# A change to a kernel

A Trainium2 kernel in Tile for eight cores. Each change is traced through the code before it is run; then its result is given, and at the end why.

## The inputs

From the reference program:

~~~python
D_MODEL = 1024
BATCH = 1
SEQ = 512
DEPTH = 1
DEC_BATCH = 1
DEC_SEQ = 512
PAST_LEN = 128
GRID_W = 64
QBLK = 128
D_PLE = 256
EPS = 1e-6
H_A = 4
DH_A = 64
W_A = H_A * 2 * DH_A
H_B = 8
KV_B = 2
REP_B = H_B // KV_B
DH_B = 64
W_B = H_B * DH_B
ROPE_THETA = 10000.0
H_C = 8
DH_C = 64
W_C = H_C * DH_C
NA_ROWS = 8
NA_COLS = 16
T5_BUCKETS = 32
T5_MAX_DIST = 128
IN_SIZES = (
    2 * H_A * DH_A, 2 * H_A * DH_A, W_A, W_A,
    W_B, KV_B * DH_B, KV_B * DH_B, W_B,
    W_C, W_C, W_C, W_C,
    3 * D_MODEL,
)
IN_W = sum(IN_SIZES)
kernel_name = "hybrid_diff_gqa_natten_encoder"
_drawn_inputs = setup_float32
def setup_float32(seed: int = 0) -> dict:
    key = jax.random.key(0)
    ks = jax.random.split(key, 20)
    f32 = jnp.float32
    def nrm(k, shape, scale):
        return jax.random.normal(k, shape, f32) * scale
    return {
        "x_prompt": nrm(ks[0], (BATCH, SEQ, D_MODEL), 1.0),
        "x_sample": nrm(ks[1], (DEC_BATCH, DEC_SEQ, D_MODEL), 1.0),
        "p_prompt": nrm(ks[2], (DEPTH, BATCH, SEQ, D_PLE), 1.0),
        "p_sample": nrm(ks[3], (DEPTH, DEC_BATCH, DEC_SEQ, D_PLE), 1.0),
        "t5_table": nrm(ks[4], (T5_BUCKETS, 2 * H_A), 0.2),
        "pre_norm_g": 1.0 + nrm(ks[5], (DEPTH, D_MODEL), 0.1),
        "w_in": nrm(ks[6], (DEPTH, D_MODEL, IN_W), D_MODEL ** -0.5),
        "lambda_qk": nrm(ks[7], (DEPTH, 4, DH_A), 0.1),
        "subln_g": 1.0 + nrm(ks[8], (DEPTH, 2 * DH_A), 0.1),
        "q_norm_g": 1.0 + nrm(ks[9], (DEPTH, DH_B), 0.1),
        "k_norm_g": 1.0 + nrm(ks[10], (DEPTH, DH_B), 0.1),
        "na_rpb": nrm(ks[11], (DEPTH, H_C, 2 * NA_ROWS - 1, 2 * NA_COLS - 1), 0.2),
        "w_branch_a": nrm(ks[12], (DEPTH, W_A, D_MODEL), W_A ** -0.5),
        "w_branch_b": nrm(ks[13], (DEPTH, W_B, D_MODEL), W_B ** -0.5),
        "w_branch_c": nrm(ks[14], (DEPTH, W_C, D_MODEL), W_C ** -0.5),
        "w_out": nrm(ks[15], (DEPTH, D_MODEL, D_MODEL), D_MODEL ** -0.5),
        "post_norm_g": 1.0 + nrm(ks[16], (DEPTH, D_MODEL), 0.1),
        "w_ple_proj": nrm(ks[17], (DEPTH, D_PLE, D_MODEL), D_PLE ** -0.5),
        "w_ple_gate": nrm(ks[18], (DEPTH, D_MODEL, D_MODEL), D_MODEL ** -0.5),
    }
def setup_float32(seed=0):
    import zlib
    import numpy as np
    out = dict(_drawn_inputs(seed))
    spreads = {}
    factors = {'q_norm_g': 8.0, 'k_norm_g': 8.0, 'na_rpb': 3.795}
    for name, (base, spread) in spreads.items():
        noise = np.random.default_rng([zlib.crc32(name.encode()), seed]).standard_normal(out[name].shape)
        drawn = base * np.exp(spread * noise) if base else spread * noise
        out[name] = __import__('jax').numpy.asarray(drawn.astype(out[name].dtype))
    for name, factor in factors.items():
        out[name] = (out[name] * factor).astype(out[name].dtype)
    return out
def setup_inputs():
    return {k: jnp.asarray(v).astype(jnp.bfloat16) for k, v in setup_float32(0).items()}
~~~

## The kernel

This version passes the check below.

~~~python
import math
import contextlib
import numpy as np
import concourse.bass as bass
from concourse import mybir
from concourse.kernels.custom_comms.operand import DstId, remote_transfer
from concourse.libnrt import PhysicalAddress, get_dma_mask_from_physical, logical_to_physical_core_id
BF = mybir.dt.bfloat16
F32 = mybir.dt.float32
ACTF = mybir.ActivationFunctionType
ALU = mybir.AluOpType
AX = mybir.AxisListType
GROUPS = [list(range(8))]
ENGINES = {
    mybir.EngineType.SP, mybir.EngineType.Pool, mybir.EngineType.PE, mybir.EngineType.DVE, mybir.EngineType.Activation,
}
EPS = 1e-6
NEG = -1e30
def input_shard_spec():
    return {}
def _t5_onehot():
    rel = np.arange(-511, 512)
    nb, max_exact = 16, 8
    ret = np.where(rel > 0, nb, 0)
    n = np.abs(rel)
    nf = np.maximum(n, 1).astype(np.float32)
    large = max_exact + (
        np.log(nf / np.float32(max_exact)) / np.float32(math.log(128 / max_exact)) * np.float32(nb - max_exact)
    ).astype(np.int32)
    large = np.minimum(large, nb - 1)
    bucket = ret + np.where(n < max_exact, n, large)
    oh = np.zeros((32, 1024), np.float32)
    oh[bucket, np.arange(1023)] = 1.0
    return oh
def _rope():
    t = np.arange(512)
    row, col = (t // 64).astype(np.float32), (t % 64).astype(np.float32)
    inv = np.float32(10000.0) ** (-np.arange(16, dtype=np.float32) / np.float32(16))
    ang = np.stack([row[:, None] * inv, col[:, None] * inv], axis=1)
    ang = np.stack([ang, ang], axis=2)
    cos, sin = np.cos(ang), np.sin(ang).copy()
    sin[:, :, 0, :] *= -1.0
    return cos.reshape(512, 64), sin.reshape(512, 64)
LINES = 8
def _route_to_rank0(arm):
    rank = arm.logical % 8
    node = arm.node_id_4 & 1
    first = arm.logical - rank
    target = logical_to_physical_core_id(first, node, trn_type="TRN2")
    legal = get_dma_mask_from_physical(arm.pa.phys, target)
    use = [e for e in range(16) if legal >> e & 1][-LINES:]
    assert len(use) == LINES and target // 8 == arm.pa.phys // 8
    return rank, PhysicalAddress.from_phys(target), sum(1 << e for e in use)
def _np_bf16(a):
    return np.asarray(a).astype(mybir.dt.np(BF))
def kernel(tc, ins, outs):
    nc = tc.nc
    xp, xs = ins["x_prompt"], ins["x_sample"]
    w_in = ins["w_in"]
    pid = nc.partition_id()
    s = pid % 2
    j = pid // 2
    kvg = pid // 4
    ident_d = nc.inline_tensor(_np_bf16(np.eye(128)), name="c_ident")
    oh_d = nc.inline_tensor(_np_bf16(_t5_onehot()), name="c_onehot")
    cos, sin = _rope()
    rope_np = np.stack([cos, sin], axis=1).reshape(4, 128, 2, 64).transpose(1, 2, 0, 3)
    rope_d = nc.inline_tensor(np.ascontiguousarray(rope_np.astype(np.float32)), name="c_rope")
    qc = np.arange(64)
    sc = np.clip(qc - 8, 0, 48)
    ok = (qc[None, :] >= sc[:, None]) & (qc[None, :] < sc[:, None] + 16)
    cm = np.where(ok, 0.0, NEG)[::-1]
    cmask_d = nc.inline_tensor(_np_bf16(np.concatenate([cm, cm], 0)), name="c_cmask")
    scr_a = nc.dram_tensor("scr_a", [2, 1024], BF)
    scr_c = nc.dram_tensor("scr_c", [2, 576], BF)
    zpad_d = nc.inline_tensor(_np_bf16(np.zeros((2, 48))), name="c_zpad")
    zpad2_d = nc.inline_tensor(_np_bf16(np.zeros((2, 63))), name="c_zpad2")
    with (
        tc.sbuf_pool(name="cst", bufs=1) as cp,
        tc.sbuf_pool(name="wrk", bufs=2) as wk,
        tc.psum_pool(name="ps", bufs=2) as ps,
    ):
        warm = cp.tile([128, 1], F32, name="warm")
        nc.vector.memset(warm[:], 0.0)
        nc.scalar.activation(warm[:], warm[:], ACTF.Exp)
        ident = cp.tile([128, 128], BF, name="ident")
        nc.scalar.dma_start(out=ident[:], in_=ident_d[:, :])
        xt = cp.tile([128, 4, 1024], BF, name="xt", tag="s0")
        x_parts = [slice(0, 1), slice(1, 2), slice(2, 4)]
        x_loads = [[], []]
        for r in x_parts:
            for loads, src, cond in zip(x_loads, (xp, xs), (s == 0, s != 0)):
                loads.append(
                    nc.sync.dma_start(
                        out=xt[:, r, :],
                        in_=src[0, r.start * 128:r.stop * 128, :].rearrange("(a p) d -> p a d", p=128), cond=cond,
                    ).ins
                )
        for first, second in zip(*x_loads):
            tc.declare_no_dep(second, first, reason="only one of the two runs")
        def reads_x(ins, rb):
            for loads in x_loads:
                tc.add_manual_dep(
                    ins, loads[min(rb, 2)].name,
                    mybir.DependencyInfo(mybir.DependencyClass.Sync, mybir.DependencyReason.DATA),
                )
        t5t = cp.tile([32, 2], BF, name="t5t")
        oh = cp.tile([32, 1024], BF, name="oh", tag="thg")
        preg = cp.tile([128, 8], BF, name="preg")
        gq = cp.tile([128, 4, 64], BF, name="gq")
        rope = cp.tile([128, 2, 4, 64], F32, name="rope", tag="mT")
        cmask = cp.tile([128, 64], BF, name="cmask")
        lam_in = cp.tile([128, 4, 64], BF, name="lam_in")
        sgc = cp.tile([128, 1], BF, name="sgc")
        fb = cp.tile([128, 2, 16, 64], BF, name="fb")
        v = cp.tile([128, 4, 5, 66], BF, name="v")
        identf = cp.tile([128, 128], F32, name="identf")
        nhalf = cp.tile([128, 16], F32, name="nhalf")
        preg32 = cp.tile([128, 8], F32, name="preg32")
        prow = cp.tile([8, 128], BF, name="prow", tag="x1T")
        tz = cp.tile([128, 2, 896], BF, name="tz")
        relb = cp.tile([2, 1024], BF, name="relb", tag="xon")
        tcols = [j * 128, 512 + j * 128, 3328 + j * 128, 3840 + j * 128, 1536 + j * 128, 2816 + j * 128, 4864 + j * 128]
        wTall = cp.tile([128, 8, 8, 128], BF, name="wTall", tag="s1")
        wT = [wTall[:, i] for i in range(7)]
        wV = cp.tile([128, 8, 512], BF, name="wV", tag="s2")
        xo = cp.tile([128, 1024], BF, name="xo")
        po = cp.tile([128, 256], BF, name="po")
        def wslice(col, n):
            return w_in[0, :, bass.ds(col, n)].rearrange("(k p) n -> p k n", p=128)
        def ldT(i):
            nc.sync.dma_start(out=wT[i], in_=wslice(tcols[i], 128))
        def rsqrt(out, in_, n):
            nc.gpsimd.tensor_tensor(out=out, in0=in_, in1=nhalf[:, 0:n], op=ALU.pow)
        ssq = cp.tile([128, 8], F32, name="ssq")
        rx = cp.tile([128, 8], F32, name="rx")
        hT = cp.tile([128, 8, 512], BF, name="hT", tag="s3")
        def row_factor(src, i, eng):
            junk = wk.tile([128, 1024], BF, name="junk")
            if eng:
                r = nc.scalar.activation(junk[:], src, ACTF.Square, accum_out=ssq[:, i:i + 1])
            else:
                r = nc.vector.tensor_tensor_reduce(
                    out=junk[:], in0=src, in1=src, scale=1.0, scalar=0.0, op0=ALU.mult, op1=ALU.add,
                    accum_out=ssq[:, i:i + 1],
                )
            if i < 4:
                reads_x(r.ins, i)
        def rsqrt_rows(a, b):
            nc.vector.tensor_scalar(
                out=ssq[:, a:b], in0=ssq[:, a:b], scalar1=1.0 / 1024, scalar2=EPS, op0=ALU.mult, op1=ALU.add
            )
            rsqrt(rx[:, a:b], ssq[:, a:b], b - a)
        flip = [0]
        def evac(out, in_):
            flip[0] ^= 1
            if flip[0]:
                nc.scalar.copy(out=out, in_=in_)
            else:
                nc.vector.tensor_copy(out=out, in_=in_)
        def x_half(rb, kg):
            tp = ps.tile([128, 4, 128], BF, name="tp0", tag=["tp", "S", "o", "pj"][rb], bufs=2)
            for k in range(4):
                t = nc.tensor.transpose(tp[:, k, :], xt[:, rb, (kg * 4 + k) * 128:(kg * 4 + k + 1) * 128], ident[:])
                reads_x(t.ins, rb)
            return tp
        def x_out(rb, kg, tp, act):
            rows = slice(rb * 128, (rb + 1) * 128)
            if act:
                for k in range(4 * kg, 4 * kg + 4):
                    nc.scalar.activation(hT[:, k, rows], tp[:, k - 4 * kg, :], ACTF.Copy, scale=preg32[:, k:k + 1])
            else:
                nc.vector.tensor_tensor(
                    out=hT[:, kg * 4:kg * 4 + 4, rows], in0=tp[:],
                    in1=preg[:, kg * 4:kg * 4 + 4].unsqueeze(2).to_broadcast([128, 4, 128]), op=ALU.mult,
                )
        RB = cp.tile([128, 512], F32, name="RB", tag="x1T")
        bqk = cp.tile([128, 4, 192], F32, name="bqk", tag="x1")
        bk, bq = bqk[:, :, 0:64], bqk[:, :, 64:192]
        def token_proj(rb, part):
            p = ps.tile([128, 512], F32, name="pj", bufs=2)
            c = part * 256
            for k in range(8):
                nc.tensor.matmul(
                    p[:, 0:256], lhsT=hT[:, k, rb * 128:(rb + 1) * 128], rhs=wV[:, k, c:c + 256],
                    start=(k == 0), stop=(k == 7),
                )
            if part == 0:
                nc.scalar.activation(bqk[:, rb, :], p[:, 64:256], ACTF.Copy, scale=rx[:, rb:rb + 1])
                nc.scalar.activation(v[:, rb, 2, 0:64], p[:, 0:64], ACTF.Copy, scale=rx[:, rb:rb + 1])
            else:
                pv4 = p[:, 0:256].rearrange("p (g d) -> p g d", d=64)
                nc.scalar.activation(v[:, rb, 0:2, 0:64], pv4[:, 0:2], ACTF.Copy, scale=rx[:, rb:rb + 1])
                nc.vector.tensor_scalar(
                    out=v[:, rb, 3:5, 0:64], in0=pv4[:, 2:4], scalar1=rx[:, rb:rb + 1], scalar2=None, op0=ALU.mult
                )
        def projT(i):
            p = ps.tile([128, 512], F32, name="pj", bufs=2)
            for k in range(8):
                nc.tensor.matmul(p[:], lhsT=wT[i][:, k, :], rhs=hT[:, k, :], start=(k == 0), stop=(k == 7))
            return p
        def proj_halves(i, then):
            p = ps.tile([128, 512], F32, name="pj", bufs=2)
            for k in range(8):
                nc.tensor.matmul(p[:], lhsT=wT[i][:, k, :], rhs=hT[:, k, :], start=(k == 0), stop=(k == 7))
                if k == 3:
                    yield
            then(p)
            yield
        def evac_qk(p, scale, name, rev=0):
            t = cp.tile([128, 512], BF, name=name)
            o, a, r = t[:], p[:], RB[:]
            if rev:
                o, a, r = (z.rearrange("p (a b) -> p a b", b=rev) for z in (o, a, r))
                o = o[:, :, ::-1]
            nc.vector.scalar_tensor_tensor(out=o, in0=a, scalar=scale, in1=r, op0=ALU.mult, op1=ALU.mult)
            return t
        ysend = [cp.tile([128, 512], BF, name=f"ysend{b}") for b in range(3)]
        yrecv = [cp.tile([128, 8, 64], BF, name=f"yrecv{b}") for b in range(3)]
        gT = [None] * 3
        def gate(b, p):
            gx = wk.tile([128, 512], BF, name="gx")
            nc.vector.tensor_tensor(out=gx[:], in0=p[:], in1=RB[:], op=ALU.mult)
            th = wk.tile([128, 512], BF, name="th")
            nc.scalar.activation(th[:], gx[:], ACTF.Tanh, scale=0.5)
            g = cp.tile([128, 512], BF, name=f"gT{b}")
            nc.vector.scalar_tensor_tensor(out=g[:], in0=th[:], scalar=1.0, in1=gx[:], op0=ALU.add, op1=ALU.mult)
            if b == 0:
                nc.vector.tensor_scalar(out=g[:], in0=g[:], scalar1=sg4[:], scalar2=None, op0=ALU.mult)
            gT[b] = g
        with tc.manual_schedule(engines=ENGINES):
            zeros = wk.tile([128, 512], BF, name="junk2")
            nc.vector.memset(zeros[:], 0.0)
            def keep_busy(n):
                idle = ps.tile([128, 512], F32, name="idle", tag="o", bufs=2)
                for _ in range(n):
                    nc.tensor.matmul(idle[:], lhsT=zeros[:, 0:128], rhs=zeros[:], start=True, stop=True)
            keep_busy(8)
            nc.gpsimd.dma_start(out=prow[:], in_=ins["pre_norm_g"][0, :].rearrange("(k p) -> k p", p=128))
            nc.vector.memset(nhalf[:], -0.5)
            with nc.allow_non_contiguous_dma(reason="small"):
                nc.gpsimd.dma_start(out=t5t[:], in_=ins["t5_table"][:, bass.ds(j * 2, 2)])
            nc.gpsimd.dma_start(
                out=scr_c[:, 48:513],
                in_=ins["na_rpb"][0, bass.ds(j * 2, 2), :, :].rearrange("h a b -> h (a b)"),
            )
            nc.scalar.dma_start(out=scr_c[:, 0:48], in_=zpad_d[:, :])
            nc.gpsimd.dma_start(out=scr_c[:, 513:576], in_=zpad2_d[:, :])
            nc.gpsimd.tensor_copy(out=identf[:], in_=ident[:])
            for a in range(2):
                nc.gpsimd.memset(fb[:, :, 15 * a:15 * a + 1, :], 0.0)
            nc.gpsimd.memset(v[:, :, 0:2, 64:66], 1.0)
            nc.gpsimd.memset(v[:, :, 2:5, 64:66], 2.0)
            nc.sync.dma_start(out=wV[:, :, 64:128], in_=wslice(2560 + kvg * 64, 64))
            nc.sync.dma_start(out=wV[:, :, 128:256], in_=wslice(2048 + j * 128, 128))
            nc.sync.dma_start(out=wV[:, :, 0:64], in_=wslice(2688 + kvg * 64, 64))
            nc.sync.dma_start(out=gq[:, 0, :], in_=ins["q_norm_g"][0, :].partition_broadcast(128))
            nc.sync.dma_start(out=gq[:, 2, :], in_=ins["k_norm_g"][0, :].partition_broadcast(128))
            nc.sync.dma_start(out=rope[:], in_=rope_d[:, :, :, :])
            nc.sync.dma_start(out=oh[:], in_=oh_d[:, :])
            ldT(0)
            ldT(1)
            ldT(5)
            nc.sync.dma_start(out=wV[:, :, 256:384], in_=wslice(1024 + j * 128, 128))
            nc.sync.dma_start(out=wV[:, :, 384:512], in_=wslice(4352 + j * 128, 128))
            tp = ps.tile([128, 8], BF, name="tp0", tag="pj", bufs=2)
            nc.tensor.transpose(tp[:], prow[:], ident[0:8, 0:8])
            nc.vector.tensor_copy(out=preg[:], in_=tp[:])
            nc.vector.tensor_copy(out=preg32[:], in_=tp[:])
            row_factor(xt[:, 0, :], 0, False)
            for rb in range(4):
                for kg in range(2):
                    tp = x_half(rb, kg)
                    x_out(rb, kg, tp, (rb, kg) in ((0, 1), (2, 1)))
                if rb == 0:
                    row_factor(xt[:, 1, :], 1, True)
                if rb == 1:
                    keep_busy(3)
                    rsqrt_rows(0, 2)
                    gsw = gq[:].rearrange("p (i c) (a h f) -> p i c a h f", c=2, a=2, h=2)
                    for i in range(2):
                        for hh in range(2):
                            nc.gpsimd.tensor_copy(out=gsw[:, i, 1, :, hh, :], in_=gsw[:, i, 0, :, 1 - hh, :])
                    row_factor(xt[:, 2, :], 2, True)
            keep_busy(3)
            row_factor(xt[:, 3, :], 3, True)
            tabq = cp.tile([128, 2, 4, 64], F32, name="tabq", tag="wpe")
            tabk = cp.tile([128, 2, 4, 64], F32, name="tabk")
            gains = [gq[:, i, :].unsqueeze(1).to_broadcast([128, 4, 64]) for i in range(4)]
            nc.gpsimd.tensor_tensor(out=tabk[:, 1], in0=rope[:, 1], in1=gains[3], op=ALU.mult)
            rsqrt_rows(2, 4)
            for c in (1, 0):
                nc.vector.scalar_tensor_tensor(
                    out=tabq[:, c], in0=rope[:, c], scalar=0.125, in1=gains[c], op0=ALU.mult, op1=ALU.mult
                )
            nc.vector.tensor_tensor(out=tabk[:, 0], in0=rope[:, 0], in1=gains[2], op=ALU.mult)
            sqk = cp.tile([128, 4, 3], F32, name="sqk")
            rqk = cp.tile([128, 4, 3], F32, name="rqk")
            sq = cp.tile([128, 4, 192], F32, name="sq", tag="pe")
            k32 = cp.tile([128, 4, 64], F32, name="k32", tag="rpk")
            k2 = cp.tile([128, 4, 64], F32, name="k2", tag="rp2")
            q32 = cp.tile([128, 4, 2, 64], F32, name="q32", tag="wg5")
            q2 = cp.tile([128, 4, 2, 64], F32, name="q2", tag="wg4")
            kn = cp.tile([128, 4, 2, 64], BF, name="kn")
            qn = cp.tile([128, 4, 2, 2, 64], BF, name="qn", tag="yo0")
            def halves_of(ap, heads):
                return ap.rearrange("p (g h f) -> p g h f", h=2, f=16) if heads == 1 else ap.rearrange(
                    "p e (g h f) -> p e g h f", h=2, f=16
                )
            def swap_k(rb):
                xv, tv, sv = (halves_of(z, 1) for z in (bk[:, rb], k2[:, rb], tabk[:, 1, rb]))
                for hh in range(2):
                    nc.gpsimd.tensor_tensor(out=tv[:, :, hh, :], in0=xv[:, :, 1 - hh, :], in1=sv[:, :, hh, :], op=ALU.mult)
            def swap_q(rb):
                xv, tv = (halves_of(z, 2) for z in (bq[:, rb].rearrange("p (e d) -> p e d", e=2), q2[:, rb]))
                sv = halves_of(tabq[:, 1, rb], 1)
                for hh in range(2):
                    nc.vector.tensor_tensor(
                        out=tv[:, :, :, hh, :], in0=xv[:, :, :, 1 - hh, :],
                        in1=sv[:, :, hh, :].unsqueeze(1).to_broadcast([128, 2, 2, 16]), op=ALU.mult,
                    )
            for rb in range(4):
                token_proj(rb, 0)
                nc.scalar.activation(sq[:, rb, :], bqk[:, rb, :], ACTF.Square)
                swap_k(rb)
                nc.vector.reduce_sum(
                    out=sqk[:, rb, :], in_=sq[:, rb, :].rearrange("p (h d) -> p h d", d=64), axis=AX.X
                )
                swap_q(rb)
                nc.vector.tensor_tensor(
                    out=q32[:, rb], in0=bq[:, rb].rearrange("p (e d) -> p e d", e=2),
                    in1=tabq[:, 0, rb].unsqueeze(1).to_broadcast([128, 2, 64]), op=ALU.mult,
                )
                nc.vector.tensor_tensor(out=k32[:, rb], in0=bk[:, rb], in1=tabk[:, 0, rb], op=ALU.mult)
                if rb % 2:
                    sl = slice(rb - 1, rb + 1)
                    nc.vector.tensor_scalar(
                        out=sqk[:, sl], in0=sqk[:, sl], scalar1=1.0 / 64, scalar2=EPS, op0=ALU.mult, op1=ALU.add
                    )
            nc.gpsimd.tensor_tensor(out=rqk[:, :, 0], in0=sqk[:, :, 0], in1=nhalf[:, 0:4], op=ALU.pow)
            for sl in (slice(0, 2), slice(2, 4)):
                nc.gpsimd.tensor_tensor(
                    out=rqk[:, sl, 1:3], in0=sqk[:, sl, 1:3], in1=nhalf[:, 0:4].rearrange("p (a b) -> p a b", b=2), op=ALU.pow
                )
            nc.vector.tensor_tensor(out=k32[:], in0=k32[:], in1=k2[:], op=ALU.add)
            nc.vector.tensor_tensor(out=qn[:, :, :, 0, :], in0=q32[:], in1=q2[:], op=ALU.add)
            nc.vector.tensor_tensor(out=k32[:], in0=k32[:], in1=rqk[:, :, 0:1].to_broadcast([128, 4, 64]), op=ALU.mult)
            rps = ps.tile([128, 512], F32, name="o", tag="o", bufs=2)
            for rb in range(4):
                nc.tensor.matmul(
                    rps[:, rb * 128:(rb + 1) * 128], lhsT=rx[:, rb:rb + 1].to_broadcast([128, 128]), rhs=identf[:],
                    start=True, stop=True,
                )
            nc.scalar.copy(out=RB[:], in_=rps[:])
            relp = [ps.tile([2, 512], F32, name="S", bufs=2) for _ in range(2)]
            for c in range(2):
                nc.tensor.matmul(relp[c][:], lhsT=t5t[:], rhs=oh[:, c * 512:(c + 1) * 512], start=True, stop=True)
                nc.scalar.copy(out=relb[:, c * 512:(c + 1) * 512], in_=relp[c][:])
            nc.sync.dma_start(out=scr_a[:, :], in_=relb[:])
            nc.scalar.copy(out=kn[:, :, 0, :], in_=k32[:])
            nc.scalar.copy(out=qn[:, :, :, 1, :], in_=qn[:, :, :, 0, :])
            nc.vector.tensor_tensor(out=kn[:, :, 1, :], in0=k32[:], in1=kn[:, :, 0, :], op=ALU.subtract)
            pq = projT(0)
            pk = []
            akT_steps = proj_halves(1, pk.append)
            next(akT_steps)
            def tok2T(src, name, act=True):
                tp = ps.tile([128, 4, 128], BF, name="tp", bufs=2)
                for rb in range(4):
                    nc.tensor.transpose(tp[:, rb, :], src(rb), ident[:])
                t = cp.tile([128, 512], BF, name=name)
                if act:
                    nc.scalar.copy(out=t[:], in_=tp[:].rearrange("p a d -> p (a d)"))
                else:
                    nc.vector.tensor_copy(out=t[:], in_=tp[:].rearrange("p a d -> p (a d)"))
                return t
            aqT = evac_qk(pq, 0.125, "aqT", 128)
            bqT = [None] * 2
            bqT[0] = tok2T(lambda rb: qn[:, rb, 0].rearrange("p e d -> p (e d)"), "bqT0")
            bkT = tok2T(lambda rb: kn[:, rb].rearrange("p h d -> p (h d)"), "bkT")
            bqT[1] = tok2T(lambda rb: qn[:, rb, 1].rearrange("p e d -> p (e d)"), "bqT1", False)
        tc.no_sync_barrier()
        wg = [cp.tile([128, 8, 512], BF, name=f"wg{c}", tag="s0" if c == 0 else f"wg{c}") for c in range(6)]
        wb = cp.tile([128, 12, 1024], BF, name="wb")
        with tc.manual_schedule(engines={mybir.EngineType.SP, mybir.EngineType.Pool}):
            for i in (2, 3, 4):
                ldT(i)
            for h, (xx, pp) in enumerate([(xp, ins["p_prompt"]), (xs, ins["p_sample"])]):
                nc.sync.dma_start(out=xo[h * 64:(h + 1) * 64, :], in_=xx[0, bass.ds(pid * 64, 64), :])
                nc.sync.dma_start(out=po[h * 64:(h + 1) * 64, :], in_=pp[0, 0, bass.ds(pid * 64, 64), :])
            nc.sync.dma_start(out=tz[:], in_=bass.AP(scr_a, 0, [[1, 128], [1024, 2], [1, 896]]))
            nc.sync.dma_start(out=cmask[:], in_=cmask_d[:, :])
            nc.sync.dma_start(out=lam_in[:], in_=ins["lambda_qk"][0, :, :].partition_broadcast(128))
            with nc.allow_non_contiguous_dma(reason="small"):
                nc.sync.dma_start(out=sgc[:], in_=ins["subln_g"][0, :].unsqueeze(1))
            ldT(6)
            for a in range(2):
                for h in range(2):
                    nc.sync.dma_start(
                        out=fb[a * 64:(a + 1) * 64, h, a:a + 15, :],
                        in_=bass.AP(scr_c, h * 576, [[1, 64], [31, 15], [1, 64]]),
                    )
            big = []
            def load(out, in_):
                big.append(nc.sync.dma_start(out=out, in_=in_).ins)
                if len(big) > 2:
                    tc.add_manual_dep(
                        big[-1], big[-3].name,
                        mybir.DependencyInfo(mybir.DependencyClass.Sync, mybir.DependencyReason.DATA),
                    )
            for c in (1, 2, 3, 4, 5, 0):
                load(wg[c][:], w_in[0, :, 5376 + c * 512:5376 + (c + 1) * 512].rearrange("(k p) n -> p k n", p=128))
            for b in (1, 0, 2):
                load(
                    wb[:, 4 * b:4 * b + 4, :],
                    ins[f"w_branch_{'abc'[b]}"][0, :, :].rearrange("(k p) n -> p k n", p=128),
                )
            lprod = cp.tile([128, 2, 64], F32, name="lprod")
            lamv = lam_in[:].rearrange("p (a b) d -> p a b d", a=2)
            nc.gpsimd.tensor_tensor(out=lprod[:], in0=lamv[:, :, 0, :], in1=lamv[:, :, 1, :], op=ALU.mult)
            lsum = cp.tile([128, 2], F32, name="lsum")
            nc.vector.reduce_sum(out=lsum[:], in_=lprod[:], axis=AX.X)
            lexp = cp.tile([128, 2], F32, name="lexp")
            nc.scalar.activation(lexp[:], lsum[:], ACTF.Exp)
            nlam = cp.tile([128, 1], F32, name="nlam")
            nc.vector.scalar_tensor_tensor(
                out=nlam[:], in0=lexp[:, 1:2], scalar=-0.2, in1=lexp[:, 0:1], op0=ALU.add, op1=ALU.subtract
            )
            sg4 = cp.tile([128, 1], F32, name="sg4")
            nc.vector.tensor_scalar(out=sg4[:], in0=sgc[:], scalar1=0.4, scalar2=None, op0=ALU.mult)
            at = {}
            def softmax(S, bias_ap, total=None, scale=1.0):
                nmx = wk.tile([128, 1], F32, name="nmx", bufs=6)
                P = wk.tile([128, 512], BF, name="P", bufs=6)
                if bias_ap is not None:
                    t = wk.tile([128, 512], F32, name="t", tag="t", bufs=3)
                    nc.vector.tensor_tensor_reduce(
                        out=t[:], in0=S[:], in1=bias_ap, scale=-1.0, scalar=3.0e38, op0=ALU.add, op1=ALU.min,
                        accum_out=nmx[:],
                    )
                    at["exp"] = nc.scalar.activation(P[:], t[:], ACTF.Exp, bias=nmx[:], scale=-1.0, accum_out=total)
                else:
                    nc.vector.tensor_reduce(out=nmx[:], in_=S[:], axis=AX.X, op=ALU.max, negate=True)
                    nc.vector.tensor_scalar(out=nmx[:], in0=nmx[:], scalar1=scale, scalar2=None, op0=ALU.mult)
                    nc.scalar.activation(P[:], S[:], ACTF.Exp, bias=nmx[:], scale=scale)
                return P
            def transposed(P, tag="tp"):
                tp = ps.tile([128, 4, 128], BF, name="tp", tag=tag, bufs=2)
                for kb in range(4):
                    at["turn"] = nc.tensor.transpose(tp[:, kb, :], P[:, kb * 128:(kb + 1) * 128], ident[:])
                PT = wk.tile([128, 4, 128], BF, name="PT", bufs=3)
                at["PT"] = nc.vector.tensor_copy(out=PT[:], in_=tp[:])
                return PT
            def pv(PT, v, n):
                o = ps.tile([128, 512], F32, name="o", bufs=2)
                for kb in range(4):
                    at["pv"] = nc.tensor.matmul(o[:, 0:n], lhsT=PT[:, kb, :], rhs=v(kb), start=(kb == 0), stop=(kb == 3))
                return o
            def finish(b, qb, yn):
                rev = [128, 128, 64][b]
                def rows(ap):
                    ap = ap.rearrange("p (a r) -> p a r", r=rev)
                    return ap if b == 1 else ap[:, :, ::-1]
                tp = ps.tile([128, 4, 128], BF, name="tp", bufs=2)
                at["yT"] = nc.tensor.transpose(tp[:, 0, :], yn[:], ident[:])
                at["ysend"] = nc.vector.tensor_tensor(
                    out=rows(ysend[b][:, qb * 128:(qb + 1) * 128]), in0=tp[:, 0, :].rearrange("p (a r) -> p a r", r=rev),
                    in1=rows(gT[b][:, qb * 128:(qb + 1) * 128]), op=ALU.mult,
                )
            def exchange(cc, b):
                inc = cc.remote_dma_broadcast_einops(
                    yrecv[b][:], ysend[b][:], remote_sem=cc.sems[b], rearrange="R p (S r) -> S p R r", sizes={"r": 64}
                )
                cc.wait_inc(cc.sems[b], inc, acquire=[yrecv[b][:]])
            class TileA:
                def __init__(self, qb, m):
                    self.qb, self.m = qb, m
                def scores(self):
                    m, qb = self.m, self.qb
                    S = ps.tile([128, 512], F32, name="S", bufs=2)
                    i = nc.tensor.matmul(
                        S[:], lhsT=aqT[m * 64:(m + 1) * 64, qb * 128:(qb + 1) * 128], rhs=akT[m * 64:(m + 1) * 64, :],
                        start=True, stop=True,
                    )
                    off = 384 - 128 * qb
                    self.l = wk.tile([128, 1], F32, name="rl", bufs=6)
                    self.P = softmax(S, tz[:, m, off:off + 512], self.l[:])
                    heads_a[qb, m] = self
                    return i
                def turn(self):
                    if self.m == 0:
                        return
                    first = heads_a[self.qb, 0]
                    c = wk.tile([128, 1], F32, name="c")
                    nc.vector.reciprocal(out=c[:], in_=self.l[:])
                    nc.vector.scalar_tensor_tensor(
                        out=c[:], in0=c[:], scalar=first.l[:], in1=nlam[:], op0=ALU.mult, op1=ALU.mult
                    )
                    both = wk.tile([128, 512], BF, name="both")
                    nc.vector.scalar_tensor_tensor(
                        out=both[:], in0=self.P[:], scalar=c[:], in1=first.P[:], op0=ALU.mult, op1=ALU.add
                    )
                    self.PT = transposed(both)
                def values(self):
                    if self.m == 0:
                        return
                    o = pv(self.PT, lambda kb: v[:, kb, 0:2, 0:64], 128)
                    rl = wk.tile([128, 1], F32, name="rl", bufs=6)
                    nc.vector.reciprocal(out=rl[:], in_=heads_a[self.qb, 0].l[:])
                    y = wk.tile([128, 128], F32, name="y")
                    nc.scalar.activation(y[:], o[:, 0:128], ACTF.Copy, scale=rl[:])
                    ss = wk.tile([128, 1], F32, name="ss")
                    junk = wk.tile([128, 128], F32, name="junk2")
                    nc.vector.tensor_tensor_reduce(
                        out=junk[:], in0=y[:], in1=y[:], scale=1.0, scalar=0.0, op0=ALU.mult, op1=ALU.add,
                        accum_out=ss[:],
                    )
                    nc.vector.tensor_scalar(
                        out=ss[:], in0=ss[:], scalar1=1.0 / 128, scalar2=EPS, op0=ALU.mult, op1=ALU.add
                    )
                    r = wk.tile([128, 1], F32, name="r")
                    rsqrt(r[:], ss[:], 1)
                    yn = wk.tile([128, 128], BF, name="yn")
                    nc.vector.tensor_scalar(out=yn[:], in0=y[:], scalar1=r[:], scalar2=None, op0=ALU.mult)
                    return lambda: finish(0, self.qb, yn)
            class TileBC:
                def __init__(self, b, qb, h, qk, vv, bias):
                    self.a = (b, qb, h, qk, vv, bias)
                def scores(self):
                    b, qb, h, qk, vv, bias = self.a
                    S = ps.tile([128, 512], F32, name="S", bufs=2)
                    ql, kr = qk(h)
                    i = nc.tensor.matmul(S[:], lhsT=ql[:, qb * 128:(qb + 1) * 128], rhs=kr, start=True, stop=True)
                    self.P = softmax(S, bias(h, qb), scale=rqk[:, qb, 1 + h:2 + h] if b == 1 else 1.0)
                    return i
                def turn(self, last=False):
                    self.PT = transposed(self.P, "S" if last else "tp")
                def values(self):
                    b, qb, h, qk, vv, bias = self.a
                    o = pv(self.PT, lambda kb: vv(h, kb), 65)
                    if h == 0:
                        heads_bc[b, qb] = wk.tile([128, 128], BF, name="yn")
                    yn = heads_bc[b, qb]
                    rl = wk.tile([128, 1], F32, name="rl", bufs=6)
                    at["rl"] = nc.vector.reciprocal(out=rl[:], in_=o[:, 64:65])
                    nc.scalar.activation(yn[:, h * 64:(h + 1) * 64], o[:, 0:64], ACTF.Copy, scale=rl[:])
                    if h == 1:
                        return lambda: finish(b, qb, yn)
            heads_a, heads_bc, late = {}, {}, {}
            tiles = [
                TileBC(1, qb, h, lambda h: (bqT[h][:], bkT[:]), lambda h, kb: v[:, kb, 2, 0:65], lambda h, qb: None)
                for qb in range(4) for h in range(2)
            ]
            tiles += [TileA(qb, m) for qb in range(4) for m in range(2)]
            tiles += [
                TileBC(
                    2, qb, h, lambda h: (late["cqT"][h * 64:(h + 1) * 64, :], late["ckT"][h * 64:(h + 1) * 64, :]),
                    lambda h, kb: v[:, kb, 3 + h, 0:65],
                    lambda h, qb: fb[:, h, 7 - 2 * qb:15 - 2 * qb, :].rearrange("p a k -> p (a k)"),
                )
                for qb in range(4) for h in range(2)
            ]
            thg = cp.tile([128, 6, 512], BF, name="thg")
            hTo = cp.tile([128, 8, 128], BF, name="hTo")
            pT = cp.tile([128, 2, 128], BF, name="pT")
            xon = cp.tile([128, 1024], BF, name="xon", tag="xon")
            def mask_windows():
                for h in range(2):
                    nc.gpsimd.tensor_tensor(
                        out=fb[:, h], in0=fb[:, h], in1=cmask[:].unsqueeze(1).to_broadcast([128, 16, 64]), op=ALU.add
                    )
            def own_norm():
                row_factor(xo[:], 4, True)
                rsqrt_rows(4, 5)
                nc.scalar.activation(xon[:], xo[:], ACTF.Copy, scale=rx[:, 4:5])
            def own_rows():
                for kg in range(2):
                    tp = ps.tile([128, 4, 128], BF, name="tp", bufs=2)
                    for k in range(4):
                        nc.tensor.transpose(tp[:, k, :], xon[:, (kg * 4 + k) * 128:(kg * 4 + k + 1) * 128], ident[:])
                    nc.vector.tensor_tensor(
                        out=hTo[:, kg * 4:kg * 4 + 4, :], in0=tp[:],
                        in1=preg[:, kg * 4:kg * 4 + 4].unsqueeze(2).to_broadcast([128, 4, 128]), op=ALU.mult,
                    )
                tp = ps.tile([128, 4, 128], BF, name="tp", bufs=2)
                for k in range(2):
                    nc.tensor.transpose(tp[:, k, :], po[:, k * 128:(k + 1) * 128], ident[:])
                nc.vector.tensor_scalar(out=pT[:], in0=tp[:, 0:2, :], scalar1=0.5, scalar2=None, op0=ALU.mult)
            def own_gate(c):
                p = ps.tile([128, 4, 128], F32, name="pj", bufs=2)
                for i in range(4):
                    for k in range(8):
                        nc.tensor.matmul(
                            p[:, i, :], lhsT=wg[c][:, k, i * 128:(i + 1) * 128], rhs=hTo[:, k, :],
                            start=(k == 0), stop=(k == 7),
                        )
                    if i == 1:
                        yield
                with tc.issue_after(at["exp"].ins) if c == 0 else contextlib.nullcontext():
                    nc.scalar.activation(thg[:, c, :], p[:].rearrange("p a r -> p (a r)"), ACTF.Tanh, scale=0.5)
                yield
            def last_loads():
                late["wpe"] = wpe = cp.tile([128, 2, 1024], BF, name="wpe")
                load(wpe[:], ins["w_ple_proj"][0, :, :].rearrange("(k p) n -> p k n", p=128))
                late["wo"] = wo = cp.tile([128, 8, 1024], BF, name="wo", tag="s1")
                for i in range(2):
                    load(
                        wo[:, 4 * i:4 * i + 4, :],
                        ins["w_out"][0, i * 512:(i + 1) * 512, :].rearrange("(k p) n -> p k n", p=128),
                    )
                late["pgb"] = pgb = cp.tile([128, 1024], BF, name="pgb", tag="rp2")
                load(pgb[:], ins["post_norm_g"][0, :].partition_broadcast(128))
            def load_wpg(i):
                mark = wk.tile([1, 1], F32, name="mark")
                m = nc.gpsimd.memset(mark[:], 0.0).ins
                late["wpg", i] = cp.tile([128, 4, 1024], BF, name=f"wpg{i}", tag=f"s{2 + i}")
                load(
                    late["wpg", i][:],
                    ins["w_ple_gate"][0, i * 512:(i + 1) * 512, :].rearrange("(k p) n -> p k n", p=128),
                )
                tc.add_manual_dep(
                    big[-1], m.name, mybir.DependencyInfo(mybir.DependencyClass.Sync, mybir.DependencyReason.DATA)
                )
            prs = {}
            def branch_steps(b, c):
                late["p", b, c] = p = ps.tile([128, 512], F32, name="pj", bufs=2)
                for i in range(4):
                    for k in range(4):
                        at["branch"] = nc.tensor.matmul(
                            p[:, i * 128:(i + 1) * 128],
                            lhsT=wb[:, 4 * b + k, c * 512 + i * 128:c * 512 + (i + 1) * 128],
                            rhs=yrecv[b][:, 2 * k:2 * k + 2, :].rearrange("p a r -> p (a r)"),
                            start=(k == 0), stop=(k == 3),
                        )
                    if i % 2:
                        yield
            def branch_mm(b, c):
                for _ in branch_steps(b, c):
                    pass
                return late["p", b, c]
            def branch_out(b, c, p, behind=None):
                prs[b, c] = pr = wk.tile([128, 512], BF, name="pr", bufs=6)
                with tc.issue_after(behind.ins) if behind else contextlib.nullcontext():
                    nc.vector.scalar_tensor_tensor(
                        out=pr[:], in0=thg[:, 2 * b + c, :], scalar=1.0, in1=p[:], op0=ALU.add, op1=ALU.mult
                    )
            def branch(b, c):
                branch_out(b, c, branch_mm(b, c))
            def branch_sum(c):
                prs["s", c] = a2 = wk.tile([128, 512], BF, name="a2")
                nc.vector.tensor_tensor(out=a2[:], in0=prs[0, c][:], in1=prs[1, c][:], op=ALU.add)
            def once(*fs):
                for f in fs:
                    f()
                yield
            def put(name, f):
                return lambda p: late.__setitem__(name, f(p))
            gates = [proj_halves(4 + b, lambda p, b=b: gate(b, p)) for b in range(3)]
            av = [once(lambda rb=rb: token_proj(rb, 1)) for rb in range(4)]
            fill = [[av[0]]]
            cq = proj_halves(2, put("cqT", lambda p: evac_qk(p, 0.125, "cqT", 64)))
            ck = proj_halves(3, put("ckT", lambda p: evac_qk(p, 1.0, "ckT")))
            own = [own_gate(c) for c in range(6)]
            fill += [[cq, av[1]], [once(own_norm), cq], [ck, av[2]], [ck], [once(own_rows), gates[0]], [gates[0], av[3]]]
            fill += [[once(mask_windows), gates[2]]]
            fill += [[gates[2], once(last_loads)]]
            for c in (1, 2, 3, 4, 5, 0):
                fill += [[own[c]], [own[c]]]
            fill += [[], [], []]
            with tc.collective(replica_groups=GROUPS, shared_outs=[y[:] for y in yrecv], sems=3) as cc:
                ahead = [tiles[0].scores(), tiles[1].scores()]
                with tc.issue_after(ahead[1].ins):
                    next(akT_steps)
                akT = evac_qk(pk[0], 1.0, "akT")
                for _ in gates[1]:
                    pass
                tiles[0].turn()
                done = {}
                def complete(i):
                    if done.get(i):
                        done[i]()
                    for last, b in ((15, 1), (15, 0), (23, 2)):
                        if i == last:
                            exchange(cc, b)
                            if b != 1:
                                load_wpg(b // 2)
                def step(i):
                    if i % 2 == 0 and i + 2 < len(tiles):
                        for t in tiles[i + 2:i + 4]:
                            ahead.append(t.scores())
                    if i + 1 < len(tiles):
                        tiles[i + 1].turn(**({"last": True} if i >= 21 else {}))
                    complete(i - 1)
                    done[i] = tiles[i].values()
                for i in range(23):
                    step(i)
                    for g in fill[i]:
                        with tc.issue_after(ahead[min(i + 2, 23)].ins):
                            next(g)
                b0 = branch_steps(1, 0)
                with tc.issue_after(at["turn"].ins):
                    next(b0)
                with tc.issue_after(at["branch"].ins):
                    step(23)
                with tc.issue_after(at["pv"].ins):
                    next(b0)
                with tc.issue_after(at["branch"].ins):
                    done[23]()
                branch_out(1, 0, late["p", 1, 0], at["ysend"])
                with tc.issue_after(at["yT"].ins):
                    p = branch_mm(1, 1)
                branch_out(1, 1, p, at["ysend"])
                exchange(cc, 2)
                load_wpg(1)
            for c in range(2):
                branch(0, c)
                branch_sum(c)
            wo, pgb, wpe = (late[n] for n in ("wo", "pgb", "wpe"))
            wpg = [late["wpg", i] for i in range(2)]
            every = [cp.tile([128, 2, 8, 256], BF, name=f"every{c}", tag=f"wg{c + 1}") for c in range(2)]
            with tc.collective(replica_groups=GROUPS, shared_outs=[e[:] for e in every], sems=4, stream="out") as cc:
                mT = cp.tile([128, 8, 128], BF, name="mT")
                zg = cp.tile([128, 1024], BF, name="zg", tag="x1")
                x1T = cp.tile([128, 8, 128], BF, name="x1T", tag="x1T")
                halves = [slice(0, 512), slice(512, 1024)]
                for c in range(2):
                    branch(2, c)
                    nc.vector.tensor_tensor(
                        out=mT[:, 4 * c:4 * c + 4, :].rearrange("p a r -> p (a r)"), in0=prs["s", c][:], in1=prs[2, c][:],
                        op=ALU.add,
                    )
                zp = [ps.tile([128, 512], F32, name="S", bufs=2) for _ in range(2)]
                for kg in range(2):
                    for c in range(2):
                        for k in range(4 * kg, 4 * kg + 4):
                            z_at = nc.tensor.matmul(
                                zp[c][:], lhsT=mT[:, k, :], rhs=wo[:, k, halves[c]], start=(k == 0), stop=(k == 7)
                            )
                zs = cp.tile([128, 2], F32, name="zs")
                zt = cp.tile([128, 1], F32, name="zt")
                for c in range(2):
                    junk = wk.tile([128, 512], BF, name="junk3", tag="junk")
                    nc.scalar.activation(junk[:], zp[c][:], ACTF.Square, accum_out=zs[:, c:c + 1])
                    if c == 0:
                        zt_at = nc.vector.tensor_scalar(
                            out=zs[:, 0:1], in0=zs[:, 0:1], scalar1=1.0 / 1024, scalar2=4 * EPS, op0=ALU.mult, op1=ALU.add
                        )
                    else:
                        zt_at = nc.vector.scalar_tensor_tensor(
                            out=zt[:], in0=zs[:, 1:2], scalar=1.0 / 1024, in1=zs[:, 0:1], op0=ALU.mult, op1=ALU.add
                        )
                    with tc.issue_after(zt_at.ins):
                        nc.vector.tensor_tensor(out=zg[:, halves[c]], in0=zp[c][:], in1=pgb[:, halves[c]], op=ALU.mult)
                zr = cp.tile([128, 1], F32, name="zr")
                rsqrt(zr[:], zt[:], 1)
                zdiag = cp.tile([128, 128], BF, name="zdiag")
                nc.vector.tensor_scalar(out=zdiag[:], in0=ident[:], scalar1=zr[:], scalar2=None, op0=ALU.mult)
                tps = [ps.tile([128, 4, 128], F32, name="x1p", tag="tp", bufs=2) for _ in range(2)]
                pe = cp.tile([128, 1024], BF, name="pe", tag="xon")
                with tc.issue_after(z_at.ins):
                    pp = [ps.tile([128, 512], F32, name="pp", tag="pj", bufs=2) for _ in range(2)]
                    for c in range(2):
                        for k in range(2):
                            nc.tensor.matmul(
                                pp[c][:], lhsT=pT[:, k, :], rhs=wpe[:, k, halves[c]], start=(k == 0), stop=(k == 1)
                            )
                    for src, rhs, first in ((xo, ident, True), (zg, zdiag, False)):
                        for c in range(2):
                            for k in range(4):
                                nc.tensor.matmul(
                                    tps[c][:, k, :], lhsT=src[:, (c * 4 + k) * 128:(c * 4 + k + 1) * 128], rhs=rhs[:],
                                    start=(first and k == 0), stop=(k == 3 and not first),
                                )
                for c in range(2):
                    nc.scalar.copy(out=pe[:, halves[c]], in_=pp[c][:])
                nc.scalar.copy(out=x1T[:, 0:4, :], in_=tps[0][:])
                nc.vector.tensor_copy(out=x1T[:, 4:8, :], in_=tps[1][:])
                bp = [ps.tile([128, 512], F32, name="bp", tag="pj" if i < 2 else "o", bufs=2) for i in range(4)]
                for i in range(4):
                    for k in range(8):
                        nc.tensor.matmul(
                            bp[i][:, 0:256], lhsT=x1T[:, k, :], rhs=wpg[k // 4][:, k % 4, i * 256:(i + 1) * 256],
                            start=(k == 0), stop=(k == 7),
                        )
                x1pe = cp.tile([128, 1024], BF, name="x1pe", tag="wg5")
                yo = cp.tile([128, 1024], BF, name="yo")
                ths = []
                def out_gate(i):
                    ths.append(wk.tile([128, 256], BF, name="gth", tag="th"))
                    nc.scalar.activation(ths[i][:], bp[i][:, 0:256], ACTF.Tanh, scale=0.5)
                def out_row(i):
                    sl = slice(i * 256, (i + 1) * 256)
                    nc.vector.scalar_tensor_tensor(
                        out=x1pe[:, sl], in0=zg[:, sl], scalar=zr[:], in1=xo[:, sl], op0=ALU.mult, op1=ALU.add
                    )
                    nc.vector.tensor_tensor(out=x1pe[:, sl], in0=x1pe[:, sl], in1=pe[:, sl], op=ALU.add)
                def out_sum(i):
                    sl = slice(i * 256, (i + 1) * 256)
                    u = wk.tile([128, 256], BF, name="gu", tag="a2")
                    nc.vector.tensor_tensor(out=u[:], in0=ths[i][:], in1=pe[:, sl], op=ALU.mult)
                    nc.vector.tensor_tensor(out=yo[:, sl], in0=u[:], in1=x1pe[:, sl], op=ALU.add)
                for i in range(4):
                    out_row(i)
                for i in range(4):
                    out_gate(i)
                    out_sum(i)
                for si in range(2):
                    nc.scalar.dma_start(
                        out=outs[si][0, 0:64, :], in_=yo[si * 64:(si + 1) * 64, :], cond=(pid == 0),
                    )
                for arm in tc.SwitchCoreId([mybir.EngineType.Pool], n=256):
                    rank, at, mask = _route_to_rank0(arm)
                    if rank == 0:
                        cc.wait_entry_barrier(synchronizes=[e[:] for e in every])
                    for i in range(4):
                        if rank == 0:
                            cc.wait_inc(cc.sems[i], 7 * LINES, acquire=[every[i // 2][:, i % 2]])
                        else:
                            cc.remote_dma_fused([
                                remote_transfer(
                                    dst_ids=[DstId(rid=at.rid, pnc=at.pnc)], dma_engine_mask=mask,
                                    remote_sem=cc.sems[i].sem, src=yo[:, i * 256:(i + 1) * 256], dst=every[i // 2][:, i % 2, rank, :],
                                )
                            ])
                for i in range(4):
                    c, q = divmod(i, 2)
                    sl = slice(i * 256, (i + 1) * 256)
                    for si in range(2):
                        nc.sync.dma_start(
                            out=outs[si][0, 64:512, sl].rearrange("(r p) d -> p r d", p=64),
                            in_=every[c][si * 64:(si + 1) * 64, q, 1:8, :], cond=(pid == 0),
                        )
~~~

## The check

Each version is built for the chip and then run in the instruction-level simulator with its race detector on. The run must end, and the outputs must be finite and agree with the reference within bounds. A version can fail by a data race, a semaphore race, a deadlock, NaN or inf, wrong values, a read of memory that it has not written, or a refusal by the build. The simulator fills memory that was never written with NaN and refuses most reads of bytes that still belong to an earlier tile. Tile gives a tile its slot at its first write; tiles of one tag take their slots in the order in which the code first writes them, while other ready work may be reordered; a deadlock over slots is found when the kernel is built.

## Change 1, to the kernel above

~~~diff
--- before.py
+++ after.py
@@ -224,9 +224,10 @@
             th = wk.tile([128, 512], BF, name="th")
             nc.scalar.activation(th[:], gx[:], ACTF.Tanh, scale=0.5)
             g = cp.tile([128, 512], BF, name=f"gT{b}")
-            nc.vector.scalar_tensor_tensor(out=g[:], in0=th[:], scalar=1.0, in1=gx[:], op0=ALU.add, op1=ALU.mult)
+            eng = nc.vector if b == 1 else nc.gpsimd
+            eng.scalar_tensor_tensor(out=g[:], in0=th[:], scalar=1.0, in1=gx[:], op0=ALU.add, op1=ALU.mult)
             if b == 0:
-                nc.vector.tensor_scalar(out=g[:], in0=g[:], scalar1=sg4[:], scalar2=None, op0=ALU.mult)
+                eng.tensor_scalar(out=g[:], in0=g[:], scalar1=sg4[:], scalar2=None, op0=ALU.mult)
             gT[b] = g
         with tc.manual_schedule(engines=ENGINES):
             zeros = wk.tile([128, 512], BF, name="junk2")
@@ -564,11 +565,9 @@
             hTo = cp.tile([128, 8, 128], BF, name="hTo")
             pT = cp.tile([128, 2, 128], BF, name="pT")
             xon = cp.tile([128, 1024], BF, name="xon", tag="xon")
-            def mask_windows():
-                for h in range(2):
-                    nc.gpsimd.tensor_tensor(
-                        out=fb[:, h], in0=fb[:, h], in1=cmask[:].unsqueeze(1).to_broadcast([128, 16, 64]), op=ALU.add
-                    )
+            def mask_windows(i):
+                w = fb[:, i // 2, 8 * (i % 2):8 * (i % 2) + 8]
+                nc.gpsimd.tensor_tensor(out=w, in0=w, in1=cmask[:].unsqueeze(1).to_broadcast([128, 8, 64]), op=ALU.add)
             def own_norm():
                 row_factor(xo[:], 4, True)
                 rsqrt_rows(4, 5)
@@ -662,11 +661,13 @@
             ck = proj_halves(3, put("ckT", lambda p: evac_qk(p, 1.0, "ckT")))
             own = [own_gate(c) for c in range(6)]
             fill += [[cq, av[1]], [once(own_norm), cq], [ck, av[2]], [ck], [once(own_rows), gates[0]], [gates[0], av[3]]]
-            fill += [[once(mask_windows), gates[2]]]
+            fill += [[gates[2]]]
             fill += [[gates[2], once(last_loads)]]
             for c in (1, 2, 3, 4, 5, 0):
                 fill += [[own[c]], [own[c]]]
             fill += [[], [], []]
+            for i in range(4):
+                fill[4 + i].append(once(lambda i=i: mask_windows(i)))
             with tc.collective(replica_groups=GROUPS, shared_outs=[y[:] for y in yrecv], sems=3) as cc:
                 ahead = [tiles[0].scores(), tiles[1].scores()]
                 with tc.issue_after(ahead[1].ins):
~~~

### Trace

1. The diff, hunk by hunk.
   - Hunk 1, `gate`: for b = 0 and b = 2 the `scalar_tensor_tensor` writing `g` (tag `gT{b}`, [128, 512] bf16) moves from VectorE to GpSimd. For b = 0 the in-place `tensor_scalar` by `sg4[:]` moves too. b = 1 stays on VectorE.
   - Hunk 2, `mask_windows`: two adds on `fb[:, h]` ([128, 16, 64]) become a function of i that adds `cmask` to one 8-row window.
   - Hunk 3: the mask call leaves `fill[7]`; four single-use generators are appended to `fill[4]` to `fill[7]`.
   - No tile, tag, semaphore, PSUM bank or DMA is added.

2. Memory legality in hunk 1. The Trainium skill's PSUM page says GpSimd cannot access PSUM. Does a moved instruction touch PSUM? The read of `p` is `nc.vector.tensor_tensor(out=gx[:], in0=p[:], in1=RB[:], ...)`, and it stays on VectorE. The moved instruction reads `th` and `gx`, both `wk` SBUF tiles, and writes `g`, a `cp` SBUF tile. The second reads `g` and `sg4`, an SBUF [128, 1] fp32 tile, and writes `g`. All start at partition 0 and span 128 partitions. No PSUM operand reaches GpSimd.

3. Operation legality. The ops are add and mult with an immediate 1.0, then mult by a per-partition fp32 scalar. GpSimd already runs `tensor_tensor` with pow, mult and add on floats here, but no printed line runs `scalar_tensor_tensor` or `tensor_scalar` on it. The Trainium skill does not say whether GpSimd lacks either form. Neither operand shape nor dtype is unusual: bf16 in, bf16 out, equal [128, 512] patterns. A refusal by the build remains a residual possibility that no printed line establishes.

4. Ordering inside b = 0. The `tensor_scalar` reads and rewrites `g` directly after GpSimd wrote it. Can it see stale bytes? The skill's GPSIMD page warns that consecutive Pool instructions are not a barrier between cores, and that the danger is a read of partitions which a different core wrote. Here core k wrote partitions 16k to 16k+15 of `g`, and the same core reads those same partitions. Each core finishes its share of one instruction before starting the next. That closes the cross-core case, and both are ordinary tile accesses whose RAW and WAW dependencies Tile tracks.

5. Producers and consumers of `gT`. `th` comes from ScalarE and `gx` from VectorE; both now feed GpSimd, so Tile has cross-engine waits to emit from the tile history. `sg4` is written by `nc.vector.tensor_scalar(out=sg4[:], in0=sgc[:], ...)` before `gate(0, p)` is reached. The consumer is `finish`, which reads `rows(gT[b][...])` on VectorE.
   - gates[1] is exhausted before `tiles[0].turn()`, so `gT[1]` exists before the first finish.
   - gates[0] is advanced in `fill[5]` and `fill[6]`; `gate(0)` is traced after `step(6)`. The first `finish(0, ...)` belongs to tile 9 and is called by `complete(9)` in step 10.
   - gates[2] is advanced in `fill[7]` and `fill[8]`; the first `finish(2, ...)` is tile 17's, in step 18.
   Every read follows its write in code, under the same name, so the dependency is recorded in the right direction.

6. Window coverage. i = 0: `fb[:, 0, 0:8]`; i = 1: `fb[:, 0, 8:16]`; i = 2: `fb[:, 1, 0:8]`; i = 3: `fb[:, 1, 8:16]`. The four are disjoint and cover 2 × 16 rows once each. `w` has shape [128, 8, 64]; the broadcast `cmask[:].unsqueeze(1).to_broadcast([128, 8, 64])` agrees. Input and output are the identical window, so no element is read after a shifted write. The lambda binds `i=i`, so late binding does not make all four use i = 3.

7. Do all four generators run? `fill` has 1 + 6 + 1 + 1 + 12 + 3 = 24 entries, all separate lists. Entries 4 to 7 are `[ck]`, `[once(own_rows), gates[0]]`, `[gates[0], av[3]]` and `[gates[2]]` before the append. The loop `for i in range(23)` visits them all, and each `once` gets a single `next`, which executes the body. Entry 7 now holds gates[2] plus window 3; entry 8 still gives gates[2] its second step. No generator is exhausted early.

8. Masks against loads and readers. `fb` is written by the memsets in the first block and the SP DMAs from `scr_c`, all traced before the fill loop. The first reader is tile 16's `scores`, traced in `step(14)`, through the slice `7 - 2*qb : 15 - 2*qb`: 7:15 for qb = 0, 1:9 for qb = 3. For qb = 0 head 0 this spans windows 0 and 1, both written by step 5. Could a slice straddling two windows miss one? Both writes overlap its bytes and precede it in the trace, so dependencies on both are recorded.

9. Deadlock on the Pool queue. The second block fixes Pool and SP in code order. Among the instructions named here, Pool order becomes: lambda product, own_norm's pow, window 0, window 1, gate 0's two instructions, window 2, window 3, gate 2, then TileA's pows, then exchange and mark work. Could window 0, waiting on the `fb` DMA, block something that DMA needs? Those loads are early in SP order, behind `ldT(6)` and small loads. The tiles they fill do not wait on the later Pool instructions. Gate 0 waits on ScalarE's tanh of `proj_halves` data, which needs PE and VectorE work traced earlier; any consumer of Pool results comes later. No backward edge appears.

10. Slot cycling. `gx` and `th` have two slots. Allocation order is gate 1, gate 0, gate 2; gate 2 takes gate 1's slots, freed by VectorE's read. The later `gth` tiles, tag `th`, first reuse gate 0's slot, then gate 2's, now freed by GpSimd. Those GpSimd reads stand earlier in Pool order than anything in the output stage, so the releases arrive. `issue_after(ahead[...])` names a PE instruction and adds edges only to PE instructions, so it cannot tie Pool down.

11. Values. `(th + 1) * gx` is rounded to bf16, then scaled by `sg4`, as before; only the engine differs. Any rounding difference would be far below what bf16 already carries.

12. Weighing. Nothing examined gives a race, hang, missing write or changed value. The riskiest new access is GpSimd's in-place `tensor_scalar` on `g` with VectorE reading `gT[0]` later; the tile dependencies and per-core partition ownership of step 4 close it. The leftover risk is the build refusing the GpSimd form of `scalar_tensor_tensor`. The forecast is a pass.

Verdict before the run: it passes the check (chance of passing: 83 in 100).

### Result

The version was refused by the build.

~~~text
ValueError: I-786: Engine Pool is invalid for TensorScalarPtr instruction. Must be DVE. A scalar_tensor_tensor runs only on the Vector engine (DVE), and the compiler refuses the program. Use nc.vector.scalar_tensor_tensor
~~~

## Trying a fix

The build refuses a `scalar_tensor_tensor` on Pool: the message calls the instruction `TensorScalarPtr` and says that it must be on DVE. The change set this off with `eng = nc.vector if b == 1 else nc.gpsimd`, so `gate` issues `(th + 1) * gx` on Pool for b = 0 and b = 2. Step 3 left this refusal open and did not establish it. A repair that keeps both gates on Pool has to express the same product in instructions that Pool takes. Every float arithmetic operation already on Pool before the change is a `tensor_tensor`, so `th * gx + gx` fits as a mult and an add. The moved `tensor_scalar` takes the pointer scalar `sg4[:]`; it likely lowers to the same named instruction, so it becomes a `tensor_tensor` with `sg4` broadcast. No other Pool line uses either form.

~~~diff
--- before.py
+++ after.py
@@ -225,8 +225,11 @@
             nc.scalar.activation(th[:], gx[:], ACTF.Tanh, scale=0.5)
             g = cp.tile([128, 512], BF, name=f"gT{b}")
-            eng = nc.vector if b == 1 else nc.gpsimd
-            eng.scalar_tensor_tensor(out=g[:], in0=th[:], scalar=1.0, in1=gx[:], op0=ALU.add, op1=ALU.mult)
+            if b == 1:
+                nc.vector.scalar_tensor_tensor(out=g[:], in0=th[:], scalar=1.0, in1=gx[:], op0=ALU.add, op1=ALU.mult)
+            else:
+                nc.gpsimd.tensor_tensor(out=g[:], in0=th[:], in1=gx[:], op=ALU.mult)
+                nc.gpsimd.tensor_tensor(out=g[:], in0=g[:], in1=gx[:], op=ALU.add)
             if b == 0:
-                eng.tensor_scalar(out=g[:], in0=g[:], scalar1=sg4[:], scalar2=None, op0=ALU.mult)
+                nc.gpsimd.tensor_tensor(out=g[:], in0=g[:], in1=sg4[:].to_broadcast([128, 512]), op=ALU.mult)
             gT[b] = g
         with tc.manual_schedule(engines=ENGINES):
~~~

Pool now receives only `tensor_tensor` in the gates, a form it already runs with mixed fp32 and bf16 inputs and with broadcasts. Each in-place step reads the partitions that its own core wrote, and no tile or slot is added. The new risk is one extra bf16 rounding of `th * gx`, about the size of the rounding already in `th`. A fault that the build refusal hid, in the Pool order or the mask windows, is the smaller remaining risk. Chance of passing: 87 in 100.

The patched version passed the check.

The run confirms that the refusal is gone; the patched version was not run on a chip. It cures the fault and keeps both gates on Pool, giving up a fused instruction for a separate multiply and add, with one more bf16 rounding. "it likely lowers to the same named instruction" remains unproven. VectorE would also do for the refused operation, at the cost of that part of the change.

## Why change 1 failed

The deciding rule comes from the message: a `scalar_tensor_tensor` runs only on the Vector engine. No operand, shape, ordering or slot matters, and the immediate `scalar=1.0` does not exempt it, since the refused call has exactly that form. In the kernel before the change the same operation stood as `nc.vector.scalar_tensor_tensor`, which protected it.

On a chip. The build refuses this version, so no program exists and nothing reaches a chip.

The trace in hindsight. Step 3 went wrong. It noted that "no printed line runs `scalar_tensor_tensor` or `tensor_scalar` on it", then set this aside because "Neither operand shape nor dtype is unusual". Operands being ordinary, and `tensor_tensor` working on GpSimd, do not show that the engine accepts another form. Step 12 kept the refusal only as "leftover risk" and named an in-place `tensor_scalar` as riskiest instead.

The printed code gave a warning short of proof: every `scalar_tensor_tensor` before the change is on `nc.vector`, while the `nc.gpsimd` lines issue only `tensor_tensor`, `tensor_copy`, `memset` and DMAs. The engine rule itself had to be known.

The Pool order of step 9 and the conclusion of step 10 about `issue_after` hold. The second step of `gates[0]` runs in `fill[6]` before the appended window 2, and the edges go only to instructions on the named instruction's engine, here PE.

The patched version leaves the mask windows and the fill order as the change made them, and it passed.

To carry over. When a change moves an instruction to another engine, check that the engine accepts that instruction form, separately from its operands: a `scalar_tensor_tensor` is refused on GpSimd, while the `tensor_tensor` instructions that replace it here build.
